# Setup of the encoder trunk: a separate semaphore for the mask table, and the order of the vector engine's preparation work before the layer loop

A Trainium2 kernel in raw Bass, reviewed for correctness before it was run.

## The reference

~~~python
import math
import jax
import jax.numpy as jnp
from jax import lax
import numpy as np
D_MODEL = 1024
BATCH = 1
SEQ = 512
DEPTH = 2
N_META = 16
HG_HEADS = 8
HG_KDIM = 128
HG_VDIM = 128
HG_WIDTH = HG_HEADS * HG_VDIM
HG_QK_WIDTH = HG_HEADS * HG_KDIM
CHUNK = 16
AT_HEADS = 8
AT_HEAD_DIM = 64
AT_WIDTH = AT_HEADS * 2 * AT_HEAD_DIM
MIX_WIDTH = HG_WIDTH + AT_WIDTH
Q_BLOCK = 128
ROPE_THETA = 10000.0
NORM_EPS = 1e-6
F_FLOOR = 1e-30
IN_COLS = (HG_QK_WIDTH, HG_QK_WIDTH, HG_QK_WIDTH, HG_WIDTH, HG_WIDTH,
           AT_WIDTH, AT_WIDTH, AT_WIDTH, AT_WIDTH)
IN_WIDTH = 9216
kernel_name = "hymba_hgrn2_diffattn_encoder"
def rmsnorm(x, g):
    xf = x.astype(jnp.float32)
    ms = jnp.mean(xf * xf, axis=-1, keepdims=True)
    return xf * lax.rsqrt(ms + NORM_EPS) * g.astype(jnp.float32)
def rope_tables(L):
    inv = ROPE_THETA ** (-jnp.arange(0, AT_HEAD_DIM, 2, dtype=jnp.float32) / AT_HEAD_DIM)
    ang = jnp.arange(L, dtype=jnp.float32)[:, None] * inv[None, :]
    return jnp.cos(ang), jnp.sin(ang)
def apply_rope(t, cos, sin):
    tf = t.astype(jnp.float32)
    half = AT_HEAD_DIM // 2
    t1, t2 = tf[..., :half], tf[..., half:]
    c = cos[None, :, None, None, :]
    s = sin[None, :, None, None, :]
    return jnp.concatenate([t1 * c - t2 * s, t2 * c + t1 * s], axis=-1)
def hgrn2_chunk_scan(q, k, v, log_f):
    Bs, L, H, K = q.shape
    V = v.shape[-1]
    N = L // CHUNK
    q, k, log_f = (t.reshape(Bs, N, CHUNK, H, K) for t in (q, k, log_f))
    v = v.reshape(Bs, N, CHUNK, H, V)
    b = jnp.cumsum(log_f, axis=2)
    b_last = b[:, :, -1:]
    mask = jnp.tril(jnp.ones((CHUNK, CHUNK), dtype=bool))[:, :, None, None]
    diff = b[:, :, :, None] - b[:, :, None, :]
    dec = jnp.where(mask, jnp.exp(jnp.where(mask, diff, 0.0)), 0.0)
    att = jnp.einsum('bnthk,bnshk,bntshk->bnhts', q, k, dec)
    o_intra = jnp.einsum('bnhts,bnshv->bnthv', att, v)
    q_dec = q * jnp.exp(b)
    k_dec = k * jnp.exp(b_last - b)
    decay = jnp.exp(b_last[:, :, 0])
    def step(S, xs):
        qd, kd, vn, dn = xs
        o = jnp.einsum('bthk,bhkv->bthv', qd, S)
        S = dn[..., None] * S + jnp.einsum('bthk,bthv->bhkv', kd, vn)
        return S, o
    xs = (jnp.moveaxis(q_dec, 1, 0), jnp.moveaxis(k_dec, 1, 0),
          jnp.moveaxis(v, 1, 0), jnp.moveaxis(decay, 1, 0))
    S0 = jnp.zeros((Bs, H, K, V), jnp.float32)
    _, o_inter = lax.scan(step, S0, xs)
    o = o_intra + jnp.moveaxis(o_inter, 0, 1)
    return o.reshape(Bs, L, H, V)
def hgrn2_mixer(q, fz_fwd, fz_bwd, i_v, gate, lb, norm_gain):
    Bs, L = q.shape[:2]
    qh = q.reshape(Bs, L, HG_HEADS, HG_KDIM).astype(jnp.float32)
    vh = i_v.reshape(Bs, L, HG_HEADS, HG_VDIM).astype(jnp.float32)
    def gates(z, lb_dir):
        z = z.reshape(Bs, L, HG_HEADS, HG_KDIM).astype(jnp.float32)
        lb_dir = lb_dir.reshape(HG_HEADS, HG_KDIM)
        f = lb_dir + (1.0 - lb_dir) * jax.nn.sigmoid(z)
        k_in = (1.0 - lb_dir) * jax.nn.sigmoid(-z)
        log_f = jnp.log(jnp.maximum(f, F_FLOOR))
        return k_in, log_f
    k_f, a_f = gates(fz_fwd, lb[0])
    k_b, a_b = gates(fz_bwd, lb[1])
    flip = lambda t: jnp.flip(t, axis=1)
    o = hgrn2_chunk_scan(qh, k_f, vh, a_f) + \
        flip(hgrn2_chunk_scan(flip(qh), flip(k_b), flip(vh), flip(a_b)))
    g = gate.reshape(Bs, L, HG_HEADS, HG_VDIM).astype(jnp.float32)
    o = rmsnorm(o, norm_gain) * jax.nn.silu(g)
    return o.reshape(Bs, L, HG_WIDTH)
def diff_attention_mixer(q, k, v, gate, lam_vecs, subln_g, layer_idx, cos, sin):
    Bs, L = q.shape[:2]
    qh = apply_rope(q.reshape(Bs, L, AT_HEADS, 2, AT_HEAD_DIM), cos, sin)
    kh = apply_rope(k.reshape(Bs, L, AT_HEADS, 2, AT_HEAD_DIM), cos, sin)
    vh = v.reshape(Bs, L, AT_HEADS, 2 * AT_HEAD_DIM).astype(jnp.float32)
    lam_init = 0.8 - 0.6 * math.exp(-0.3 * layer_idx)
    lv = lam_vecs.astype(jnp.float32)
    lam = jnp.exp(jnp.sum(lv[0] * lv[1])) - jnp.exp(jnp.sum(lv[2] * lv[3])) + lam_init
    nb = -(-L // Q_BLOCK)
    pad = nb * Q_BLOCK - L
    qp = jnp.pad(qh, ((0, 0), (0, pad), (0, 0), (0, 0), (0, 0)))
    qb = qp.reshape(Bs, nb, Q_BLOCK, AT_HEADS, 2, AT_HEAD_DIM).transpose(1, 0, 2, 3, 4, 5)
    scale = AT_HEAD_DIM ** -0.5
    def block(qblk):
        s = jnp.einsum('bqhcd,bkhcd->bhcqk', qblk, kh) * scale
        p = jax.nn.softmax(s, axis=-1)
        p_diff = p[:, :, 0] - lam * p[:, :, 1]
        return jnp.einsum('bhqk,bkhv->bqhv', p_diff, vh)
    o = lax.map(block, qb)
    o = o.transpose(1, 0, 2, 3, 4).reshape(Bs, nb * Q_BLOCK, AT_HEADS, 2 * AT_HEAD_DIM)[:, :L]
    g = gate.reshape(Bs, L, AT_HEADS, 2 * AT_HEAD_DIM).astype(jnp.float32)
    o = rmsnorm(o, subln_g) * (1.0 - lam_init) * jax.nn.silu(g)
    return o.reshape(Bs, L, AT_WIDTH)
def setup_inputs(seed: int = 0) -> dict:
    key = jax.random.key(seed)
    ks = jax.random.split(key, 10)
    f32 = jnp.float32
    return {
        "x": jax.random.normal(ks[0], (BATCH, SEQ, D_MODEL), f32),
        "meta_tokens": jax.random.normal(ks[1], (N_META, D_MODEL), f32),
        "norm_g": 1.0 + 0.02 * jax.random.normal(ks[2], (DEPTH, D_MODEL), f32),
        "w_in": jax.random.normal(ks[3], (DEPTH, D_MODEL, IN_WIDTH), f32) * D_MODEL ** -0.5,
        "hg_lb_logits": jax.random.normal(ks[4], (DEPTH, 2, HG_QK_WIDTH), f32),
        "hg_norm_g": 1.0 + 0.02 * jax.random.normal(ks[5], (DEPTH, HG_VDIM), f32),
        "diff_lambda": 0.1 * jax.random.normal(ks[6], (DEPTH, 4, AT_HEAD_DIM), f32),
        "diff_subln_g": 1.0 + 0.02 * jax.random.normal(ks[7], (DEPTH, 2 * AT_HEAD_DIM), f32),
        "w_out": jax.random.normal(ks[8], (DEPTH, MIX_WIDTH, D_MODEL), f32) * MIX_WIDTH ** -0.5,
        "final_norm_g": 1.0 + 0.02 * jax.random.normal(ks[9], (D_MODEL,), f32),
    }
def reference(x, meta_tokens, norm_g, w_in, hg_lb_logits, hg_norm_g, diff_lambda,
              diff_subln_g, w_out, final_norm_g):
    dtype = x.dtype
    Bs = x.shape[0]
    meta = jnp.broadcast_to(meta_tokens[None].astype(dtype), (Bs, N_META, D_MODEL))
    h = jnp.concatenate([meta, x], axis=1)
    L = h.shape[1]
    cos, sin = rope_tables(L)
    lbp = jax.nn.softmax(hg_lb_logits.astype(jnp.float32), axis=0)
    lbs = jnp.cumsum(lbp, axis=0) - lbp[0:1]
    split_idx = [int(s) for s in np.cumsum(IN_COLS)[:-1]]
    for l in range(DEPTH):
        u = rmsnorm(h, norm_g[l]).astype(dtype)
        p = u @ w_in[l]
        hq, hf_f, hf_b, hi, hgt, aq, ak, av, agt = jnp.split(p, split_idx, axis=-1)
        o_h = hgrn2_mixer(hq, hf_f, hf_b, hi, hgt, lbs[l], hg_norm_g[l])
        o_a = diff_attention_mixer(aq, ak, av, agt, diff_lambda[l], diff_subln_g[l], l, cos, sin)
        mixed = jnp.concatenate([o_h, o_a], axis=-1).astype(dtype)
        h = h + mixed @ w_out[l]
    out = rmsnorm(h, final_norm_g).astype(dtype)
    return out[:, N_META:]
_drawn_inputs = setup_inputs
def setup_inputs(seed=0):
    import zlib
    import numpy as np
    out = dict(_drawn_inputs(seed))
    spreads = {}
    factors = {'hg_norm_g': 4.737, 'diff_subln_g': 6.23, 'final_norm_g': 2.855}
    for name, (base, spread) in spreads.items():
        noise = np.random.default_rng([zlib.crc32(name.encode()), seed]).standard_normal(out[name].shape)
        drawn = base * np.exp(spread * noise) if base else spread * noise
        out[name] = jnp.asarray(drawn.astype(out[name].dtype))
    for name, factor in factors.items():
        out[name] = (out[name] * factor).astype(out[name].dtype)
    return out
~~~

## The kernel before

This version passed the check below.

Parts that the change does not touch are left out, as marked.

~~~python
import math
from contextlib import ExitStack
import concourse.bass as bass
import numpy as np
from concourse import mybir
P = 128
DEPTH = 2
D_MODEL = 1024
N_META = 16
SEQ = 512
T = N_META + SEQ
HALF = T // 2
HG_HEADS = 8
AT_HEADS = 8
AT_HEAD_DIM = 64
HEADS = HG_HEADS + AT_HEADS
KT = D_MODEL // P
IN_TILES = 9216 // P
OUT_TILES = D_MODEL // P
NORM_EPS = 1e-6
F_FLOOR = 1e-30
ROPE_THETA = 10000.0
N_CHUNKS = SEQ // P
LEVELS = 8
META_LEVELS = 5
HG_TILES = ("zf", "zb", "q", "v", "g")
AT_TILES = ("aq", "ak", "av", "ag")
LAST = DEPTH - 1
SCALED = ("zf", "zb", "q", "v", "g", "av", "ag")
REAL_ONLY = ("q", "g", "aq", "ag", "outA", "outB", "outC")
STAGE_USE = {"zf": 0, "zb": 1, "g": 2, "aq": 0, "ak": 1, "ag": 2}
TOTALS_AT = {}
# ... lines 33 to 36 left out
TOTALS = _at
EARLY_TILES = 4
EARLY_K = KT - 1
# ... lines 40 to 49 left out
UNITS = layer_units()
LAYER_UNITS = len(UNITS)
FIRST_UNIT = {c: next(i for i, u in enumerate(UNITS) if u[1] == c and u[0] != "outA") for c in range(HEADS)}
OUT_A_END = max(i for i, u in enumerate(UNITS) if u[0] == "outA") + 1
OUT_B = UNITS.index(("outB", HEADS, 0, HEADS - 1))
OUT_LATE = OUT_B + EARLY_TILES
OUT_C = OUT_LATE + 2
TILE_ORDER = (EARLY_TILES, EARLY_TILES + 1, *range(EARLY_TILES), *range(EARLY_TILES + 2, OUT_TILES))
CUT_AFTER = {OUT_C: range(EARLY_TILES + 2), OUT_C + 1: (EARLY_TILES + 2,), OUT_C + 2: (EARLY_TILES + 3,)}
TURN_KEYS = LEVELS + 1
HG_STEPS = LEVELS + 5
KF, KB, QB, QF = range(4)
TURNS = LEVELS - 1
READY = LEVELS + 1
AT_STEPS = 2 * 6 + 1
HG_FEED = (2, 3, 3, 3, 3, 3, 4, 4, 3, 3, 3, 4, 2)
AT_FEED = (3, 3, 3, 2, 2, 3, 2, 3, 2, 3, 2, 2, 2)
LAST_FEED = (2, 2, 1, 1, 3, 3, 3, 3, 2, 3, 2, 2, 1)
STACK_AFTER = {FIRST_UNIT[c] + (12 if c == HG_HEADS + 1 else 6): c - HG_HEADS for c in range(HG_HEADS, HEADS)}
# ... lines 69 to 139 left out
def encoder_trunk(nc, x_t, w_units, norm_g, lb_logits, hg_gain, lambdas, at_gain, final_g,
                  level_masks, identity, rope, out_t):
    f32 = mybir.dt.float32
    f32r = mybir.dt.float32r
    i32 = mybir.dt.int32
    ALU = mybir.AluOpType
    ACT = mybir.ActivationFunctionType
    X = mybir.AxisListType.X
    N_RAW = 2
    N_CUT = 3
    ctx = ExitStack()
    with ctx:
        def sb(name, shape, dt=f32):
            return ctx.enter_context(nc.sbuf_tensor(name, shape, dt))
        def sem(name):
            return ctx.enter_context(nc.semaphore(name))
        h = sb("h", [P, KT, T])
        u_hi = sb("u_hi", [P, KT, T], f32r)
        u_lo = sb("u_lo", [P, KT, T], f32r)
        mix_hi = sb("mix_hi", [P, 8, T], f32r)
        mix_lo = sb("mix_lo", [P, 8, T], f32r)
        w_raw = sb("w_raw", [P, N_RAW, KT, P])
        w_hi = sb("w_hi", [P, N_CUT, KT, P], f32r)
        w_lo = sb("w_lo", [P, N_CUT, KT, P], f32r)
        masks = sb("masks", [P, LEVELS - 1, P], i32)
        ident = sb("ident", [P, P])
        ones = sb("ones", [P, P])
        cos_sin = sb("cos_sin", [P, 2, T])
        g_in = sb("g_in", [P, DEPTH, KT])
        g_final = sb("g_final", [P, KT])
        g_hg = sb("g_hg", [P, DEPTH])
        g_at = sb("g_at", [P, DEPTH])
        lb = sb("lb", [P, DEPTH, 2 * HG_HEADS])
        one_minus_lb = sb("one_minus_lb", [P, DEPTH, 2 * HG_HEADS])
        lb_work = sb("lb_work", [P, 4, 2 * HG_HEADS])
        lam_sum = sb("lam_sum", [P, DEPTH, 2])
        lam = sb("lam", [P, DEPTH])
        stage = sb("stage", [P, 2, 2, T])
        gate_f = sb("gate_f", [P, 3, T])
        totals = sb("totals", [P, 2, TOTALS])
        decay = sb("decay", [P, 4, T])
        ops = sb("ops", [P, 2, 4, T])
        qk_dec = sb("qk_dec", [P, 2, 2, T])
        q_raw = qk_dec[:, 1, 0, :]
        k_sum = qk_dec[:, 1, 1, :]
        k_level = qk_dec[:, 0, :, :]
        q_stack = sb("q_stack", [P, 2, T], f32r)
        k_stack = sb("k_stack", [P, 2, T], f32r)
        k_low = sb("k_low", [P, 2, T], f32r)
        gates = sb("gates", [P, 2, T])
        v_t = sb("v_t", [P, T])
        v_main = sb("v_main", [P, N_CHUNKS, P])
        v_meta = sb("v_meta", [P, P])
        cols = sb("cols", [P, 2 * N_CHUNKS, P])
        state_f = sb("state_f", [P, N_CHUNKS, P])
        state_b = sb("state_b", [P, N_CHUNKS, P])
        lam_in = state_f[:, :, :].rearrange("p a (b d) -> p a b d", b=2)
        lam_prod = state_b[:, 0:DEPTH, :].rearrange("p a (b d) -> p (a b) d", b=2)
        score = sb("score", [P, N_CHUNKS, P])
        score_meta = sb("score_meta", [P, P])
        o_rows = sb("o_rows", [P, N_CHUNKS + 1, P])
        o_sums = sb("o_sums", [P, N_CHUNKS + 1])
        o_inv = sb("o_inv", [P, N_CHUNKS + 1])
        minus_half = sb("minus_half", [P, N_CHUNKS + 1])
        mixed_t = sb("mixed_t", [P, T])
        sq = mixed_t
        rms_inv = sb("rms_inv", [P, T])
        eps_count = sb("eps_count", [P, 1])
        warm = sb("warm", [P, 1])
        neg_max = sb("neg_max", [P, 2, 2])
        row_sum = sb("row_sum", [P, 2, 2])
        row_inv = sb("row_inv", [P, 2, 2])
        proj = [ctx.enter_context(nc.psum_tensor(f"proj{i}", [P, 2, 512], f32)) for i in range(2)]
        pair = ctx.enter_context(nc.psum_tensor("pair", [P, 2, 512], f32))
        main = ctx.enter_context(nc.psum_tensor("main", [P, 512], f32))
        meta = ctx.enter_context(nc.psum_tensor("meta", [P, 512], f32))
        consts_in = sem("consts_in")
        tables_in = sem("tables_in")
        x_in = [sem(f"x_in{k}") for k in range(KT)]
        gain_in = sem("gain_in")
        raw_in = [sem(f"raw_in{i}") for i in range(N_RAW)]
        out_stored = sem("out_stored")
        ones_set = sem("ones_set")
        pads_set = sem("pads_set")
        hi_cut = sem("hi_cut")
        lo_cut = sem("lo_cut")
        unit_done = sem("unit_done")
        evacuated = [sem(f"evacuated{i}") for i in range(2)]
        stage_read = sem("stage_read")
        qk_ready = sem("qk_ready")
        k_widened = sem("k_widened")
        k_copied = sem("k_copied")
        level_done = sem("level_done")
        level_read = sem("level_read")
        meta_read = sem("meta_read")
        v_turned = sem("v_turned")
        v_ready = sem("v_ready")
        k_turned = sem("k_turned")
        k_ready = sem("k_ready")
        kv_done = sem("kv_done")
        states_ready = sem("states_ready")
        o_done = sem("o_done")
        sq_ready = sem("sq_ready")
        o_taken = sem("o_taken")
        o_inv_ready = sem("o_inv_ready")
        o_scaled = sem("o_scaled")
        o_turned = sem("o_turned")
        pool_step = sem("pool_step")
        root_ready = sem("root_ready")
        mixed = sem("mixed")
        mix_hi_ready = sem("mix_hi_ready")
        mix_lo_ready = sem("mix_lo_ready")
        s_done = sem("s_done")
        max_ready = sem("max_ready")
        exp_done = sem("exp_done")
        p_ready = sem("p_ready")
        p_turned = sem("p_turned")
        pt_ready = sem("pt_ready")
        pv_done = sem("pv_done")
        pv_read = sem("pv_read")
        h_sq = sem("h_sq")
        h_sq_added = sem("h_sq_added")
        h_sq_summed = sem("h_sq_summed")
        u_hi_ready = sem("u_hi_ready")
        gated = sem("gated")
        tables_scaled = sem("tables_scaled")
        u_lo_ready = sem("u_lo_ready")
        out_ready = sem("out_ready")
        bounds_ready = sem("bounds_ready")
        last_done = sem("last_done")
        last_added = sem("last_added")
        k_scaled = sem("k_scaled")
        stack_hi = sem("stack_hi")
        stack_lo = sem("stack_lo")
        stacked = sem("stacked")
        lb_exp = sem("lb_exp")
        lb_max = sem("lb_max")
        act_step = sem("act_step")
        dve_step = sem("dve_step")
        def tile_order(l):
            return TILE_ORDER if l > 0 else tuple(range(KT))
# ... lines 281 to 304 left out
            return x[:, :, first:T].rearrange("p a (b h m) -> p a b h m", h=2, m=m)[:, :, :, half, :]
        def block_totals(a, m, half):
            n = (T if m <= N_META else SEQ) // m
            skip = 1 if m == N_META else 0
            src = gate_f[:, a, 0:T] if m == 1 else \
                totals[:, a, TOTALS_AT[m] + skip:TOTALS_AT[m] + n]
            return src.rearrange("p a (b h) -> p a b h", h=2)[:, :, :, half]
        def grown(l, what, bank):
            return bank[:, 0, 0:SEQ] if short(l, what) else bank[:, :, both]
        def rows_of(l, what, x):
            return x[:, N_META:T] if short(l, what) else two(x)
        def tokens(l, what):
            return slice(N_META if short(l, what) else 0, T)
        def normed(n):
            return slice(N_META if n == DEPTH else 0, T)
        def normed_halves(n):
            return ((0, slice(0, SEQ), normed(n)),) if n == DEPTH else \
                tuple((b, both, keys) for b, keys in enumerate(halves))
        def u_out(k):
            if k < 4:
                return decay[:, k, N_META:T]
            return ops[:, 0, k - 4, N_META:T]
        def halves_of(c, first, m, cols_at, n):
            at = ops[:, c % 2, first, cols_at:cols_at + n]
            return bass.AP(tensor=at.tensor, offset=at.offset,
                           ap=[[8 * T, P], [2 * m, n // (2 * m)], [T + m, 2], [1, m]])
        def moved_halves(c, first, m):
            at = 0 if m < N_META else N_META
            whole = halves_of(c, first, m, at, T - at)
            part, blocks, half, one = whole.ap
            return bass.AP(tensor=whole.tensor, offset=whole.offset, ap=[part, half, blocks, one])
        def facing_totals(m, first):
            at = gate_f[:, :, 0:T] if m == 1 else totals[:, :, TOTALS_AT[m]:TOTALS]
            skip = 1 if m == N_META else 0
            n_pairs = (T if m < N_META else SEQ) // (2 * m)
            across = at.ap[1][0]
            start, stride = (skip + 1, across - 1) if first == KF else (across + skip + 1, -across - 1)
            return bass.AP(tensor=at.tensor, offset=at.offset + start,
                           ap=[at.ap[0], [stride, 2], [2, n_pairs], [0, m]])
        block = ctx.enter_context(nc.Block())
        @block.sync
        def _(sp):
            def stack_other(a):
                sp.wait_ge(stack_hi, 4 * (a + 1))
                for comp, rows in enumerate(comps):
                    sp.dma_start(k_stack[comps[1 - comp], comp, :].bitcast(f32),
                                 k_stack[rows, comp, :].bitcast(f32)).then_inc(stacked, 16)
                sp.wait_ge(stack_lo, 4 * a + 2)
                for comp, rows in enumerate(comps):
                    sp.dma_start(q_stack[comps[1 - comp], comp, :].bitcast(f32), gate_f[rows, 2, :])\
                        .then_inc(stacked, 16)
            sp.dma_start(g_in[:, :, :], norm_g).then_inc(gain_in, 16)
            sp.dma_start(h[:, 0, :], x_t[:, 0, :]).then_inc(x_in[0], 16)
            for u in range(DEPTH * LAYER_UNITS):
                if u == 1:
                    for k in range(1, KT):
                        sp.dma_start(h[:, k, :], x_t[:, k, :]).then_inc(x_in[k], 16)
                if u == N_RAW:
                    for dst, src in ((ident[:, :], identity), (lb[:, :, :], lb_logits), (g_hg[:, :], hg_gain),
                                     (g_at[:, :], at_gain), (g_final[:, :], final_g),
                                     (lam_in[:, :, :, :], lambdas)):
                        sp.dma_start(dst, src).then_inc(consts_in, 16)
                if u == N_RAW + 1:
                    sp.dma_start(masks[:, :, :], level_masks).then_inc(consts_in, 16)
                    sp.dma_start(cos_sin[:, :, :], rope).then_inc(tables_in, 16)
                if u == LAYER_UNITS:
                    sp.wait_ge(stage_read, 3 * HEADS)
                    sp.dma_start(cos_sin[:, :, :], rope).then_inc(tables_in, 16)
                if u >= N_RAW:
                    sp.wait_ge(lo_cut, u - N_RAW + 1)
                sp.dma_start(w_raw[:, u % N_RAW, :, :], w_units[u]).then_inc(raw_in[u % N_RAW], 16)
                if u % LAYER_UNITS in STACK_AFTER:
                    stack_other(u // LAYER_UNITS * AT_HEADS + STACK_AFTER[u % LAYER_UNITS])
            for k in range(KT):
                sp.wait_ge(out_ready, k + 1)
                sp.dma_start(out_t[k], u_out(k)).then_inc(out_stored, 16)
            sp.wait_ge(out_stored, 16 * KT)
        @block.gpsimd
        def _(pool):
            pool.memset(ones[:, :], 1.0).then_inc(ones_set, 1)
            pool.memset(eps_count[:, :], D_MODEL * NORM_EPS).then_inc(ones_set, 1)
            pool.memset(o_sums[:, :], 0.0).then_inc(ones_set, 1)
            pool.memset(minus_half[:, :], -0.5).then_inc(ones_set, 1)
            pool.memset(v_meta[:, :], 0.0).then_inc(pads_set, 1)
            pool.memset(score_meta[:, :], 0.0).then_inc(pads_set, 1)
            pool.memset(cols[:, 7, :], 0.0).then_inc(pads_set, 1)
            pool.memset(o_rows[:, N_CHUNKS, :], 0.0).then_inc(pads_set, 1)
            pool.memset(k_low[:, :, :].bitcast(f32), 0.0).then_inc(pads_set, 1)
            def invert_rms(n):
                pool.wait_ge(sq_ready, n + 1)
                if n > 0:
                    pool.wait_ge(o_scaled, n)
                pool.tensor_scalar(o_inv[:, :], o_sums[:, :], P * NORM_EPS, None, ALU.add)\
                    .then_inc(pool_step, 1)
                pool.wait_ge(pool_step, n + 1)
                pool.tensor_tensor(o_inv[:, :], o_inv[:, :], minus_half[:, :], ALU.pow)\
                    .then_inc(o_inv_ready, 1)
            def cut_mixed(n):
                pool.wait_ge(mix_hi_ready, n + 1)
                ts = tokens(n // HEADS, "outA")
                pool.tensor_tensor(mix_lo[:, n % 8, ts], mixed_t[:, ts],
                                   mix_hi[:, n % 8, ts].bitcast(f32), ALU.subtract)\
                    .then_inc(mix_lo_ready, 1)
            for l in range(DEPTH):
                for c in range(HEADS):
                    n = l * HEADS + c
                    if c > 0:
                        cut_mixed(n - 1)
                    invert_rms(n)
                cut_mixed(l * HEADS + HEADS - 1)
        @block.scalar
        def _(act):
            own = [0]
            first_squares = [0]
            def step(ins):
                own[0] += 1
                ins.then_inc(act_step, 1)
                return own[0]
            def cut_high(u):
                act.wait_ge(raw_in[u % N_RAW], 16 * (u // N_RAW + 1))
                if u >= N_CUT:
                    act.wait_ge(unit_done, u - N_CUT + 1)
                act.activation(w_hi[:, u % N_CUT, :, :], w_raw[:, u % N_RAW, :, :], ACT.Copy)\
                    .then_inc(hi_cut, 1)
            def square_h(n, k):
                wait_tile(act, n, k)
                if k >= 4:
# ... lines 432 to 660 left out
        def _(dve):
# ... lines 662 to 666 left out
            def after(w):
                dve.wait_ge(dve_step, w)
            def prepare_exponents():
                dve.wait_ge(consts_in, 16 * 6)
                w = step(dve.tensor_tensor(lb_work[:, 2, :], lb[:, 0, :], lb[:, 1, :], ALU.max))
                after(w)
# ... lines 673 to 778 left out
                    sums = rows_of(l, what, h[:, j, :])
                    dve.tensor_tensor(sums, sums, grown(l, what, proj[t % 2]), ALU.add)\
                        .then_inc(evacuated[t % 2], 1)
                    return
                if what in ("q", "v", "av"):
                    return
                if what == "outC":
                    for tile in range(EARLY_TILES):
                        first = l * LAYER_UNITS + unit_of(tile)
                        dve.wait_ge(evacuated[first % 2], evac_count(first))
                        if tile < EARLY_TILES - 1:
                            dve.wait_ge(last_done, l * (EARLY_TILES - 1) + tile + 1)
                        else:
                            dve.wait_ge(unit_done, t + 1)
                        sums = rows_of(l, what, h[:, tile, :])
                        dve.tensor_tensor(sums, sums, grown(l, what, last_out(l, tile)), ALU.add)\
                            .then_inc(last_added if tile < EARLY_TILES - 1 else evacuated[t % 2], 1)
                        add_squares(l + 1, TILE_ORDER.index(tile) - 1)
                    return
                use = n * 3 + STAGE_USE[what]
                if what in ("aq", "ak"):
                    dve.wait_ge(evacuated[t % 2], evac_count(t))
                else:
                    dve.wait_ge(gated, gated_by(l, what, c))
                if use:
                    dve.wait_ge(stage_read, use)
                ts = tokens(l, what)
                a, b = stage[:, use % 2, 0, ts], stage[:, use % 2, 1, ts]
                if what in ("zf", "zb"):
                    d = 0 if what == "zf" else 1
                    row = d * HG_HEADS + c
                    oml = one_minus_lb[:, l, row:row + 1]
                    w = step(dve.tensor_scalar(a, a, oml, lb[:, l, row:row + 1], ALU.mult, ALU.add))
                    after(w)
                    dve.tensor_scalar(gate_f[:, d, :], a, F_FLOOR, None, ALU.max)\
                        .then_inc(stage_read, 1)
                elif what == "g":
                    dve.tensor_tensor(gates[:, c % 2, ts], a, b, ALU.mult).then_inc(stage_read, 1)
                elif what == "ag":
                    dve.scalar_tensor_tensor(gates[:, c % 2, ts], a, 1.0, b, ALU.add, ALU.mult)\
                        .then_inc(stage_read, 1)
                else:
                    d = 0 if what == "aq" else 1
                    w = step(dve.stream_shuffle(b, a, [r ^ 1 for r in range(32)]))
                    after(w)
                    step(dve.tensor_tensor(a, a, cos_sin[:, 0, ts], ALU.mult))
                    w = step(dve.tensor_tensor(b, b, cos_sin[:, 1, ts], ALU.mult))
                    after(w)
                    if c > HG_HEADS:
                        dve.wait_ge(stack_lo, 4 * (l * AT_HEADS + c - HG_HEADS))
                    dve.tensor_tensor(gate_f[:, d, ts], a, b, ALU.add).then_inc(stage_read, 1)
            def stack_low(a):
                for i, stack in enumerate((q_stack, k_stack)):
                    for comp, rows in enumerate(comps):
                        dve.wait_ge(stack_hi, 4 * a + 2 * i + comp + 1)
                        low = gate_f[rows, 2, :] if i == 0 else k_low[rows, comp, :]
                        dve.tensor_tensor(low, gate_f[rows, i, :], stack[rows, comp, :].bitcast(f32),
                                           ALU.subtract).then_inc(stack_lo, 1)
            def copy_level(g, lv):
                dve.wait_ge(level_done, g * LEVELS + lv + 1)
                src = pair[:, lv % 2, :].rearrange("p (c n) -> p c n", c=N_CHUNKS)
                dve.wait_ge(level_read, g * LEVELS + lv)
                if g == 0:
                    dve.wait_ge(consts_in, 16 * 7)
                mask = masks[:, lv - 1, :].unsqueeze(1).to_broadcast([P, N_CHUNKS, P])
                dve.copy_predicated(score[:, :, :], mask, src).then_inc(level_read, 1)
            def copy_meta_levels(g):
                dve.wait_ge(level_done, g * LEVELS + META_LEVELS)
                w = step(dve.tensor_copy(score_meta[0:N_META, 0:N_META], meta[0:N_META, 0:N_META]))
                for lv in range(1, META_LEVELS):
                    after(w)
                    ins = dve.copy_predicated(score_meta[0:N_META, 0:N_META], masks[0:N_META, lv - 1, 0:N_META],
                                              meta[0:N_META, lv * N_META:(lv + 1) * N_META])
                    if lv < META_LEVELS - 1:
                        w = step(ins)
                    else:
                        ins.then_inc(meta_read, 1)
            made = {}
            def total_pairs(lv):
                m = 2 ** (lv - 1)
                first = 0 if m < N_META else N_META
                n_pairs = (T - first) // (2 * m)
                out_at = TOTALS_AT[2 * m]
                if lv > 1:
                    after(made["totals"])
                made["totals"] = step(dve.tensor_tensor(
                    totals[:, :, out_at:out_at + n_pairs],
                    block_totals(slice(0, 2), m, 0), block_totals(slice(0, 2), m, 1), ALU.mult))
            def start_operands(l, c):
                g = l * HG_HEADS + c
                dve.wait_ge(k_scaled, 2 * (g + 1))
                dve.tensor_tensor(k_sum, ops[:, c % 2, KF, :], ops[:, c % 2, KB, :], ALU.add)\
                    .then_inc(qk_ready, 1)
                t = l * LAYER_UNITS + FIRST_UNIT[c] + 2
                dve.wait_ge(evacuated[t % 2], evac_count(t))
                dve.wait_ge(stage_read, 3 * (l * HEADS + c) + 2)
                step(dve.tensor_tensor(ops[:, c % 2, QB, :], q_raw, gate_f[:, 1, :], ALU.mult))
                dve.tensor_tensor(ops[:, c % 2, QF, :], q_raw, gate_f[:, 0, :], ALU.mult)\
                    .then_inc(qk_ready, 1)
            def widen_keys(g, c, lv):
                m = 2 ** (lv - 1)
                dve.wait_ge(k_copied, g * TURNS + lv)
                if lv > 1:
                    dve.wait_ge(k_widened, g * TURNS + lv - 1)
                    after(made["totals"])
                else:
                    dve.wait_ge(qk_ready, g * READY + 1)
                keys = moved_halves(c, KF, m)
                dve.tensor_tensor(keys, keys, facing_totals(m, KF), ALU.mult).then_inc(k_widened, 1)
            def widen_queries(g, c, lv):
                m = 2 ** (lv - 1)
                dve.wait_ge(qk_ready, g * READY + lv + 1)
                dve.wait_ge(level_done, g * LEVELS + lv + 1)
                queries = moved_halves(c, QB, m)
                dve.tensor_tensor(queries, queries, facing_totals(m, QB), ALU.mult).then_inc(qk_ready, 1)
            def chain_back(g):
                dve.wait_ge(kv_done, 2 * g + 1)
                if g > 0:
                    dve.wait_ge(o_done, g)
                w = step(dve.tensor_copy(state_b[:, 3, :], pair[:, 0, 3 * P:4 * P]))
                at = TOTALS_AT[P]
                for j in (2, 1, 0):
                    after(w)
                    w = step(dve.scalar_tensor_tensor(state_b[:, j, :], state_b[:, j + 1, :],
                                                      totals[:, 1, at + j:at + j + 1],
                                                      pair[:, 0, j * P:(j + 1) * P], ALU.mult, ALU.add))
            def chain_forward(g):
# ... lines 906 to 953 left out
                        scale_tables(l)
                elif s == 1:
                    widen_keys(g, c, 1)
                    total_pairs(1)
                elif s <= LEVELS:
                    lv = s - 1
                    widen_queries(g, c, lv)
                    if lv < TURNS:
                        widen_keys(g, c, lv + 1)
                    copy_level(g, lv)
                    if lv < TURNS:
                        total_pairs(lv + 1)
                    if lv == META_LEVELS - 1 and l < LAST:
                        copy_meta_levels(g)
                elif s == TURN_KEYS:
                    if c > 0:
                        gate_main(l, c - 1)
                elif s == TURN_KEYS + 1:
                    chain_back(g)
                elif s == TURN_KEYS + 2:
                    chain_forward(g)
                    if c > 0:
                        gate_meta(l, c - 1)
            def row_max(a, i, comp):
                rows = P if i < 4 else N_META
                dve.wait_ge(s_done, 2 * before(a, 5, AT_HEADS) + 2 * i + comp + 1)
                dve.tensor_reduce(neg_max[0:rows, i % 2, comp:comp + 1], pair[0:rows, :, both],
                                  axis=mybir.AxisListType.XY, op=ALU.max, negate=True)\
                    .then_inc(max_ready, 1)
            def attend(l, c, s):
                a = l * AT_HEADS + c - HG_HEADS
                i, comp = s // 2, s % 2
                chunks, chunks_before = query_chunks(l), before(a, 5, AT_HEADS)
                if i < chunks:
                    row_max(a, i, comp)
                if s == 1:
                    scale_output(l * HEADS + c - 1)
                elif s == 2:
                    gate_main(l, c - 1)
                    gate_meta(l, c - 1)
                if comp == 0 and 1 <= i < 1 + chunks:
                    j = i - 1
                    r = slice(0, P if j < 4 else N_META)
                    dve.wait_ge(exp_done, 2 * chunks_before + 2 * j + 2)
                    w = step(dve.reciprocal(row_inv[r, j % 2, :], row_sum[r, j % 2, :]))
                    after(w)
                    w = step(dve.scalar_tensor_tensor(row_inv[r, j % 2, 1:2], row_inv[r, j % 2, 1:2],
                                                      lam[r, l:l + 1], row_sum[r, j % 2, 0:1],
                                                      ALU.mult, ALU.mult))
                    if j >= 2:
                        dve.wait_ge(p_turned, chunks_before + j - 1)
                    after(w)
                    e0, e1 = decay[r, 2 * (j % 2), :], decay[r, 2 * (j % 2) + 1, :]
                    dve.scalar_tensor_tensor(qk_dec[r, j % 2, 0, :], e1, row_inv[r, j % 2, 1:2], e0,
                                             ALU.mult, ALU.add).then_inc(p_ready, 1)
            dve.wait_ge(gain_in, 16)
            after(step(dve.tensor_scalar(g_in[:, :, :], g_in[:, :, :], math.sqrt(D_MODEL), None, ALU.mult)))
            for k in range(KT):
                cut_u_low(0, k)
                if k == 0:
                    cut_low(0)
                if 1 <= k < KT - 1:
                    add_squares(0, k)
            for u in range(1, N_CUT):
                cut_low(u)
            prepare_exponents()
            for l in range(DEPTH):
                invert_roots(l)
                for i in range(len(HG_TILES)):
                    evacuate(l, i)
                    cut_after(l, [i])
                    if l == i == 0:
                        prepare_lower_bounds()
                    if 1 <= i <= 2:
                        follow(l, i - 1)
                    if i == 2:
                        start_operands(l, 0)
                for c in range(HEADS):
                    for s in range(steps_of(c)):
                        (hgrn if c < HG_HEADS else attend)(l, c, s)
                        if c == 0 and s == 1:
                            follow(l, len(HG_TILES) - 1)
                        if s == stack_step(c) + 1 and HG_HEADS <= c + 1 < HEADS:
                            stack_low(l * AT_HEADS + c + 1 - HG_HEADS)
                        for i in [*(units_left(c - 1) if s == 0 else ()), *units_after(c, s)]:
                            evacuate(l, i)
                        for i in units_followed(c, s):
                            follow(l, i)
                        cut_after(l, units_cut(c, s))
                scale_output(l * HEADS + HEADS - 1)
                for i in units_not_followed(HEADS - 1):
                    follow(l, i)
                cut_after(l, units_cut(HEADS, 0))
                cut_after(l, units_cut(HEADS, 1))
                gate_main(l, HEADS - 1)
                gate_meta(l, HEADS - 1)
                for i in range(OUT_LATE, LAYER_UNITS):
                    follow(l, i)
                    if i > OUT_C:
                        add_squares(l + 1, TILE_ORDER.index(UNITS[i][2]) - 1)
                    if l < LAST:
                        for k in CUT_AFTER.get(i, ()):
                            cut_u_low(l + 1, k)
                    cut_after(l, [i])
            norm_out()
        @block.tensor
        def _(pe):
            def piece(l, i, k):
                what, c, j, _ = UNITS[i]
                t = l * LAYER_UNITS + i
                if k == 0:
                    pe.wait_ge(lo_cut, t + 1)
                    if t >= 2:
                        pe.wait_ge(evacuated[t % 2], evac_count(t - 2))
                    if what == "outA":
                        pe.wait_ge(mix_lo_ready, l * HEADS + HG_HEADS)
                if i == OUT_B or (i == OUT_LATE and k == EARLY_K):
                    pe.wait_ge(mix_lo_ready, l * HEADS + HG_HEADS + k + 1)
                last_k = (EARLY_K if OUT_B <= i < OUT_LATE else KT) - 1
                tile = k
                if i == 0:
                    tile = tile_order(l)[k]
                    pe.wait_ge(u_lo_ready, l * KT + k + 1)
                hi, lo = (mix_hi, mix_lo) if what in ("outA", "outB") else (u_hi, u_lo)
                wh, wl = w_hi[:, t % N_CUT, tile, :], w_lo[:, t % N_CUT, tile, :]
                for w, x, p in ((wh, hi, 0), (wh, lo, 1), (wl, hi, 2)):
                    for n, cols_n in enumerate((slice(N_META, T),) if short(l, what) else halves):
                        out = proj[t % 2][:, n, 0:SEQ if short(l, what) else HALF]
                        ins = pe.matmul(out, w, x[:, tile, cols_n],
# ... lines 1083 to 1116 left out
            def turn_v(l, c):
                if l == 0 and c == 0:
                    pe.wait_ge(consts_in, 16 * 6)
                t = l * LAYER_UNITS + FIRST_UNIT[c] + (3 if c < HG_HEADS else 2)
                pe.wait_ge(evacuated[t % 2], evac_count(t))
# ... lines 1122 to 1312 left out
def constants():
    s, t = np.meshgrid(np.arange(P), np.arange(P), indexing="ij")
    level = np.zeros((P, P), np.int64)
    for lv in range(1, LEVELS):
        level[(s ^ t) >= 2 ** (lv - 1)] = lv
    masks = np.stack([(level == lv) for lv in range(1, LEVELS)], axis=1).astype(np.int32)
    inv = np.float32(ROPE_THETA) ** (-np.arange(0, AT_HEAD_DIM, 2, dtype=np.float32) / np.float32(AT_HEAD_DIM))
    ang = np.arange(T, dtype=np.float32)[None, :] * inv.astype(np.float32)[:, None]
# ... lines 1321 to 1324 left out
    rope[:, 1] = np.sin(ang)[pair] * np.where(row % 2 == 0, -1.0, 1.0)[:, None]
    return masks, np.eye(P, dtype=np.float32), rope
def kernel(x, meta_tokens, norm_g, w_in, hg_lb_logits, hg_norm_g, diff_lambda, diff_subln_g,
           w_out, final_norm_g):
# ... lines 1329 to 1333 left out
    tokens = np.concatenate([meta_tokens, x[0]], axis=0)
    masks, identity, rope = constants()
    arrays = {
        "x_t": tokens.T.reshape(KT, P, T).transpose(1, 0, 2),
# ... lines 1338 to 1344 left out
        "final_g": final_norm_g.reshape(KT, P).T,
        "level_masks": masks,
        "identity": identity,
        "rope": rope,
# ... lines 1349 to 1351 left out
    args = [nc.dram_tensor(k, v.shape, mybir.dt.from_np(v.dtype), kind="ExternalInput").ap()
            for k, v in arrays.items()]
    out = nc.dram_tensor("out_t", (KT, P, SEQ), mybir.dt.float32, kind="ExternalOutput").ap()
# ... lines 1355 to 1358 left out
~~~

## The change

The level masks get their own semaphore, `masks_in`, so that `consts_in` counts only the six small constant loads and a wait for 96 means exactly those six. The first masked copy then waits for the mask load alone. With that separation, the vector engine runs `prepare_exponents()` straight after the first tile work and before the low cuts of weight units 1 and 2, so the inputs of the lower-bound and lambda exponentials are ready earlier. The arithmetic is unchanged.

~~~diff
--- before.py
+++ after.py
@@ -213,8 +213,9 @@
         pair = ctx.enter_context(nc.psum_tensor("pair", [P, 2, 512], f32))
         main = ctx.enter_context(nc.psum_tensor("main", [P, 512], f32))
         meta = ctx.enter_context(nc.psum_tensor("meta", [P, 512], f32))
         consts_in = sem("consts_in")
+        masks_in = sem("masks_in")
         tables_in = sem("tables_in")
         x_in = [sem(f"x_in{k}") for k in range(KT)]
         gain_in = sem("gain_in")
         raw_in = [sem(f"raw_in{i}") for i in range(N_RAW)]
@@ -364,9 +365,9 @@
                                      (g_at[:, :], at_gain), (g_final[:, :], final_g),
                                      (lam_in[:, :, :, :], lambdas)):
                         sp.dma_start(dst, src).then_inc(consts_in, 16)
                 if u == N_RAW + 1:
-                    sp.dma_start(masks[:, :, :], level_masks).then_inc(consts_in, 16)
+                    sp.dma_start(masks[:, :, :], level_masks).then_inc(masks_in, 16)
                     sp.dma_start(cos_sin[:, :, :], rope).then_inc(tables_in, 16)
                 if u == LAYER_UNITS:
                     sp.wait_ge(stage_read, 3 * HEADS)
                     sp.dma_start(cos_sin[:, :, :], rope).then_inc(tables_in, 16)
@@ -838,9 +839,9 @@
                 dve.wait_ge(level_done, g * LEVELS + lv + 1)
                 src = pair[:, lv % 2, :].rearrange("p (c n) -> p c n", c=N_CHUNKS)
                 dve.wait_ge(level_read, g * LEVELS + lv)
                 if g == 0:
-                    dve.wait_ge(consts_in, 16 * 7)
+                    dve.wait_ge(masks_in, 16)
                 mask = masks[:, lv - 1, :].unsqueeze(1).to_broadcast([P, N_CHUNKS, P])
                 dve.copy_predicated(score[:, :, :], mask, src).then_inc(level_read, 1)
             def copy_meta_levels(g):
                 dve.wait_ge(level_done, g * LEVELS + META_LEVELS)
@@ -1013,11 +1014,11 @@
                 if k == 0:
                     cut_low(0)
                 if 1 <= k < KT - 1:
                     add_squares(0, k)
+            prepare_exponents()
             for u in range(1, N_CUT):
                 cut_low(u)
-            prepare_exponents()
             for l in range(DEPTH):
                 invert_roots(l)
                 for i in range(len(HG_TILES)):
                     evacuate(l, i)
~~~

## The check

The check is the build for the chip, then a run in the instruction-level simulator with its race detector on. The run must end, and the outputs must be finite and agree with the reference within bounds. The ways it can end:

A. it passes
B. a data race: two accesses to the same memory (SBUF, PSUM or DRAM) that nothing orders, a PSUM bank conflict among them
C. a semaphore race: a wait that different increments can meet, or an increment or clear that is not ordered with a wait and can change what the wait sees
D. deadlock or hang: instructions wait on each other for ever, whether the build finds the cycle, the simulator stops, or the run times out
E. NaN or inf turns up in an output or on the way
F. wrong values: finite, but they differ from the reference by more than the check allows
G. a read of memory that was never written or still holds another tile's data, or an access out of bounds
H. the build refuses the kernel: no space, an operand or instruction that the hardware rules do not allow, or a check of the builder such as low-precision accumulation
I. the chip stops the program with an error

## The review, before the run

**Semaphore counts.** The tuple issued at `u == N_RAW` holds six loads: `ident`, `lb`, `g_hg`, `g_at`, `g_final`, `lam_in`. Each adds 16, so `consts_in` ends at 96. The visible waits on it are `dve.wait_ge(consts_in, 16 * 6)` in `prepare_exponents` and `pe.wait_ge(consts_in, 16 * 6)` in `turn_v`. Both need the full count.

For a wait that is reached before all six loads have landed: before the change a seventh load also raised `consts_in`, so partial completions of the masks could have helped fill a count of 96. That ambiguity is now gone. `masks_in` has one producer, issued once at `u == N_RAW + 1`, and its wait of 16 is the whole count.

A leftover wait for `16 * 7` on `consts_in` would hang. The only visible one, in `copy_level`, was converted. All visible mask reads are in `copy_level` and `copy_meta_levels`, both on the vector engine, so no other engine has an evident reason to wait for 112.

**Deadlock from the move.** This is the main suspicion, because `prepare_exponents()` now stands before `cut_low(1)` and `cut_low(2)`, and the sync queue waits on `lo_cut`.
- At `u = 0` and `u = 1` the queue waits for nothing.
- At `u = 2` the six constant loads come before `sp.wait_ge(lo_cut, u - N_RAW + 1)`, so they do not depend on any cut.
- At `u = 2` the queue then waits for `lo_cut` 1, which `cut_low(0)` gives inside the `k` loop, ahead of `prepare_exponents()`.
- The masks at `u = 3` are issued after that wait. Had the moved function needed them, they would still come, since they need only `lo_cut` 1.
- The weight load of `u = 3` waits for `lo_cut` 2, which comes from `cut_low(1)` after `prepare_exponents()`. The visible wait in that function does not depend on unit 3.

The scalar engine's `cut_high(1)` needs only `raw_in[1]` at 16. Its `cut_high(2)` needs `raw_in[0]` at 32, released by `lo_cut` 1. Both proceed while the vector engine waits for constants.

A cycle would need `prepare_exponents` to wait for something that needs `lo_cut` 2, such as a scalar result produced after `cut_high(3)`. The split into `prepare_exponents` and a later `prepare_lower_bounds`, called after the first evacuation, indicates that the exponential results are collected in the second function. The omitted body is the place that deserves the least trust.

**Masks.** The DMA writes `masks` once. The first reader is `copy_level(0, 1)`, behind `dve.wait_ge(masks_in, 16)`. Every `g == 0` level waits again, which is harmless. `copy_meta_levels(0)` is called after `copy_level(g, lv)` in the same vector stream, so it is covered too. Later heads follow on that engine.

**Aliased setup buffers.** `lam_in` lies in `state_f` and `lam_prod` in `state_b`. The lambda load was already issued at the same point of the sync queue, and `consts_in` at 96 covers it. The first visible reuse of `state_b` is in `chain_back`, long after setup. By name, `chain_forward` is the writer of `state_f`, and it follows. Moving the setup earlier lengthens the gap before reuse. No visible square or cut code uses these buffers.

**Step counters.** `after(w)` takes the number returned by `step`. As on the scalar engine, that number is a running count in trace order, so moving a whole function renumbers increments and waits together.

**Weights.** `cut_low(1)` and `cut_low(2)` keep their order, so `lo_cut` still counts 1, 2, 3 for units 0, 1, 2. `w_raw` is still reloaded only after its low cut. PE unit 0 needs `lo_cut` 1 and the `u_lo_ready` counts, all given earlier. Unit 1 merely waits longer.

**Build and numerics.** One more semaphore keeps the visible set below the 256 the Trainium skill's overview page gives per NeuronCore, of which some are reserved. Shapes, dtypes, tiles and PSUM use do not change, and no value is computed differently.

Chances: A 90%, B 2%, C 2%, D 4%, E 0.3%, F 0.7%, G 0.5%, H 0.4%, I 0.1%.

Forecast: A

## The result

The version passed the check. It also gave the right result on a Trainium2 chip.

## An earlier try

An earlier version of this change failed with a semaphore race:

~~~text
SemaphoreRace: DVE (I-3558) waits for semaphore $100 consts_in >= 96, which can be met by SP (I-63) (incremented it to 16), SP (I-64) (incremented it to 32), SP (I-65) (incremented it to 48), SP (I-66) (incremented it to 64), SP (I-67) (incremented it to 80), SP (I-68) (incremented it to 96) and also by SP (I-64) (incremented it to 32), SP (I-65) (incremented it to 48), SP (I-66) (incremented it to 64), SP (I-67) (incremented it to 80), SP (I-68) (incremented it to 96), SP (I-71) (incremented it to 112): on hardware the wait may pass after either.
~~~

From that version to this one:

~~~diff
--- before.py
+++ after.py
@@ -208,18 +208,19 @@
         warm = sb("warm", [P, 1])
         neg_max = sb("neg_max", [P, 2, 2])
         row_sum = sb("row_sum", [P, 2, 2])
         row_inv = sb("row_inv", [P, 2, 2])
         proj = [ctx.enter_context(nc.psum_tensor(f"proj{i}", [P, 2, 512], f32)) for i in range(2)]
         pair = ctx.enter_context(nc.psum_tensor("pair", [P, 2, 512], f32))
         main = ctx.enter_context(nc.psum_tensor("main", [P, 512], f32))
         meta = ctx.enter_context(nc.psum_tensor("meta", [P, 512], f32))
         consts_in = sem("consts_in")
+        masks_in = sem("masks_in")
         tables_in = sem("tables_in")
         x_in = [sem(f"x_in{k}") for k in range(KT)]
         gain_in = sem("gain_in")
         raw_in = [sem(f"raw_in{i}") for i in range(N_RAW)]
         out_stored = sem("out_stored")
         ones_set = sem("ones_set")
         pads_set = sem("pads_set")
         hi_cut = sem("hi_cut")
         lo_cut = sem("lo_cut")
@@ -359,19 +360,19 @@
                 if u == 1:
                     for k in range(1, KT):
                         sp.dma_start(h[:, k, :], x_t[:, k, :]).then_inc(x_in[k], 16)
                 if u == N_RAW:
                     for dst, src in ((ident[:, :], identity), (lb[:, :, :], lb_logits), (g_hg[:, :], hg_gain),
                                      (g_at[:, :], at_gain), (g_final[:, :], final_g),
                                      (lam_in[:, :, :, :], lambdas)):
                         sp.dma_start(dst, src).then_inc(consts_in, 16)
                 if u == N_RAW + 1:
-                    sp.dma_start(masks[:, :, :], level_masks).then_inc(consts_in, 16)
+                    sp.dma_start(masks[:, :, :], level_masks).then_inc(masks_in, 16)
                     sp.dma_start(cos_sin[:, :, :], rope).then_inc(tables_in, 16)
                 if u == LAYER_UNITS:
                     sp.wait_ge(stage_read, 3 * HEADS)
                     sp.dma_start(cos_sin[:, :, :], rope).then_inc(tables_in, 16)
                 if u >= N_RAW:
                     sp.wait_ge(lo_cut, u - N_RAW + 1)
                 sp.dma_start(w_raw[:, u % N_RAW, :, :], w_units[u]).then_inc(raw_in[u % N_RAW], 16)
                 if u % LAYER_UNITS in STACK_AFTER:
                     stack_other(u // LAYER_UNITS * AT_HEADS + STACK_AFTER[u % LAYER_UNITS])
@@ -833,19 +834,19 @@
                         dve.wait_ge(stack_hi, 4 * a + 2 * i + comp + 1)
                         low = gate_f[rows, 2, :] if i == 0 else k_low[rows, comp, :]
                         dve.tensor_tensor(low, gate_f[rows, i, :], stack[rows, comp, :].bitcast(f32),
                                            ALU.subtract).then_inc(stack_lo, 1)
             def copy_level(g, lv):
                 dve.wait_ge(level_done, g * LEVELS + lv + 1)
                 src = pair[:, lv % 2, :].rearrange("p (c n) -> p c n", c=N_CHUNKS)
                 dve.wait_ge(level_read, g * LEVELS + lv)
                 if g == 0:
-                    dve.wait_ge(consts_in, 16 * 7)
+                    dve.wait_ge(masks_in, 16)
                 mask = masks[:, lv - 1, :].unsqueeze(1).to_broadcast([P, N_CHUNKS, P])
                 dve.copy_predicated(score[:, :, :], mask, src).then_inc(level_read, 1)
             def copy_meta_levels(g):
                 dve.wait_ge(level_done, g * LEVELS + META_LEVELS)
                 w = step(dve.tensor_copy(score_meta[0:N_META, 0:N_META], meta[0:N_META, 0:N_META]))
                 for lv in range(1, META_LEVELS):
                     after(w)
                     ins = dve.copy_predicated(score_meta[0:N_META, 0:N_META], masks[0:N_META, lv - 1, 0:N_META],
                                               meta[0:N_META, lv * N_META:(lv + 1) * N_META])
~~~

## Which parts matter

Each of these was run through the same check:

- the change without its part at lines 368 to 368 (from `sp.dma_start(masks[:, :, :], level_masks).then_inc(consts_in, 16)`) of the kernel before: failed with a semaphore race ("SemaphoreRace: DVE (I-3558) waits for semaphore $100 consts_in >= 96, which can be met by SP (I-63) (incremented it to 16), SP (I-64) (incremented it to 32), SP (I-65) (incremented it to 48), SP (I-66) (incremented it to 64), SP (I-67) (incremented it to 80), SP (I-68) (incremented it to 96) and also by SP (I-64) (incremented it to 32), SP (I-65) (incremented it to 48), SP (I-66) (incremented it to 64), SP (I-67) (incremented it to 80), SP (I-68) (incremented it to 96), SP (I-71) (incremented it to 112): on hardware the wait may pass after either.")
- the change without its part at lines 842 to 842 (from `dve.wait_ge(consts_in, 16 * 7)`) of the kernel before: deadlocked ("DeadlockException: Deadlock detected! / simulate(): machine quiescent with 13 timeline(s) still parked — deadlock: /   core 0 I-3653: parked on SemWait { wait: SyncWait { sync_type: semaphore, id: 100, ant_name: Some("consts_in"), wait_mode: sem_ge_imm, wait_value: Some(112), wait_reg: None }, receive_overhead_ns: 7 }")

## Why

**The wait for 96.** The riskiest place is the first wait in `prepare_exponents`, `dve.wait_ge(consts_in, 16 * 6)`. The sync queue issues six loads on `consts_in` at `u == N_RAW`. It then waits for `lo_cut` 1, issues weight unit 2, and at `u == N_RAW + 1` issues the masks.

`cut_low(0)` gives `lo_cut` 1 inside the `k` loop, before the moved function. So the mask load may already be in flight while the vector engine waits for 96.

With `.then_inc(masks_in, 16)` the mask load no longer raises `consts_in`. Six loads of 16 give 96, so the wait can be met only when all six are complete.

**What the earlier try shows.** The diff between the two versions leaves only the new semaphore, so the earlier version was the move with the mask load still on `consts_in`. It failed with a semaphore race. The tool lists I-63 to I-68 as one way to reach 96, and I-64 to I-68 with I-71 as another. In the code only the mask load can bring `consts_in` to 112, so it is I-71. The second set lacks the first of the six loads.

On hardware the mixing can be finer. The Trainium skill's page "DMA: Bandwidth & Descriptors" says that the engines of a transfer each add their own part of the 16, and that two transfers in flight on one semaphore can fill each other's count. The wait could then pass with part of `lb` or another constant not yet landed. No run above shows wrong values from this.

**The first half left out.** With the mask load back on `consts_in`, the run failed with the same race message, so with the move the new target of that load is necessary. In that variant nothing raises `masks_in`, so `copy_level` could not have passed its wait; the race was reported first.

**The second half left out.** Here the mask load raises `masks_in`, but `copy_level` keeps `dve.wait_ge(consts_in, 16 * 7)`. On the sync queue the six loads and the mask load stand near the start of the unit loop. On the vector engine the waiter stands later, in the layer loop.

No line after the six loads raises `consts_in` again, so 112 is out of reach. There is no cycle and no holder still to come. The tool shows I-3653 parked on `consts_in` with `wait_value: Some(112)`.

**The mask reads.** The final wait, `dve.wait_ge(masks_in, 16)`, has one producer with one increment of 16. It stands before the first `copy_predicated` on `score`. `copy_meta_levels` follows in the same engine's stream.

**Progress after the move.** The six loads precede `sp.wait_ge(lo_cut, u - N_RAW + 1)` at unit 2, so they do not need the cuts that now come after `prepare_exponents()`. Had they been issued after the `lo_cut` wait of unit 3, the vector engine would have waited for loads that wait for `cut_low(1)`. That slip was not run.

**What stays open.** The kernel before had the shared semaphore and the same wait, placed after `cut_low(1)` and `cut_low(2)`, and it passed. The material does not show why the detector accepted it there, nor why `pe.wait_ge(consts_in, 16 * 6)` was never reported. The new semaphore without the move was not run.

## On a chip

The version also gave the right result on a Trainium2 chip, so the pass held there, though no run time is shown and any gain from the earlier preparation is open. A right result cannot by itself rule out a count race, since the Trainium skill's page "DMA: Bandwidth & Descriptors" describes increments that arrive engine by engine; here the safety rests on the code, where only the six loads raise `consts_in`.

## The review in hindsight

The review forecast a pass and was right. The step that decided it was the count on `consts_in`: "a seventh load also raised `consts_in`, so partial completions of the masks could have helped fill a count of 96. That ambiguity is now gone." The earlier try and the run without the first part failed on that ambiguity, which the tool states in whole loads rather than partial ones.

It also named the second necessary half: "A leftover wait for `16 * 7` on `consts_in` would hang." The run without that part deadlocked on that wait.

One real gap remains. The review placed the ambiguity in the old kernel, which had passed, and did not ask how the move bears on it. It had the pieces: `lo_cut` 1 comes from `cut_low(0)` ahead of `prepare_exponents()`, and the mask load is issued after that wait. Joined together, they show that the moved wait can stand while the mask load is in flight. It is the earlier try, not this reading alone, that shows the move to need the new semaphore. The review treated the two edits as separate matters.

The body of `prepare_exponents`, which it trusted least, caused no failure in the run.

## What to carry to other kernels

When a wait is moved earlier, list every increment of its semaphore that can arrive while it stands at the new place, including those meant for a later and larger count. If the wanted count can be reached before every wanted load has landed in full, give the later load its own semaphore. When a load is moved to a new semaphore, convert every wait that counted it: here converting the load alone gave a deadlock, and converting the wait alone left the race of the earlier try.
